# A change to a kernel

A Trainium2 kernel in raw Bass. Each change is traced through the code before it is run; then its result is given, and at the end why.

## The inputs

From the reference program:

~~~python
D_MODEL = 1024
BATCH = 1
SEQ = 4096
DEPTH = 1
DEC_BATCH = 8
DEC_SEQ = 4
PAST_LEN = 4096
PAGE_SIZE = 128
D_MIX = D_MODEL
POOL_W = D_MIX // 2
POOL_WINDOWS = (2, 4, 8, 16)
POOL_GROUPS = len(POOL_WINDOWS)
POOL_GC = POOL_W // POOL_GROUPS
POOL_HIST = max(POOL_WINDOWS) - 1
ATTN_W = D_MIX - POOL_W
HEAD_DIM = 64
N_HEADS = ATTN_W // HEAD_DIM
D_IN = 2 * POOL_W + 4 * ATTN_W + N_HEADS
Q_BLOCK = 128
EPS = 1e-6
ATTN_SCALE = 1.0 / math.sqrt(HEAD_DIM)
kernel_name = "hymba_pool_fox_decode_step"
_drawn_inputs = setup_inputs
def setup_inputs(seed: int = 0) -> dict:
    key = jax.random.key(seed)
    ks = jax.random.split(key, 16)
    n_pages = PAST_LEN // PAGE_SIZE
    n_used = DEC_BATCH * n_pages
    n_phys = (5 * n_used) // 4
    x_prompt = jax.random.normal(ks[0], (BATCH, SEQ, D_MODEL), jnp.float32)
    x_sample = jax.random.normal(ks[1], (DEC_BATCH, DEC_SEQ, D_MODEL), jnp.float32)
    cache_k = jax.random.normal(ks[2], (DEPTH, n_phys, PAGE_SIZE, N_HEADS, HEAD_DIM), jnp.float32)
    cache_v = jax.random.normal(ks[3], (DEPTH, n_phys, PAGE_SIZE, N_HEADS, HEAD_DIM), jnp.float32)
    cache_logf = jax.nn.log_sigmoid(1.0 + jax.random.normal(ks[4], (DEPTH, n_phys, PAGE_SIZE, N_HEADS), jnp.float32))
    state_pool = jax.random.normal(ks[5], (DEPTH, DEC_BATCH, POOL_HIST, POOL_W), jnp.float32)
    page_table = jax.random.permutation(ks[6], n_phys)[:n_used].reshape(DEC_BATCH, n_pages).astype(jnp.int32)
    norm_w = 1.0 + 0.05 * jax.random.normal(ks[7], (DEPTH, D_MODEL), jnp.float32)
    w_in = jax.random.normal(ks[8], (DEPTH, D_MODEL, D_IN), jnp.float32) * D_MODEL ** -0.5
    b_forget = 1.0 + 0.5 * jax.random.normal(ks[9], (DEPTH, N_HEADS), jnp.float32)
    pool_w = jax.random.normal(ks[10], (DEPTH, POOL_GROUPS, POOL_GC, POOL_GC), jnp.float32) * POOL_GC ** -0.5
    pool_scale = 1.0 + 0.1 * jax.random.normal(ks[11], (DEPTH, POOL_W), jnp.float32)
    w_out = jax.random.normal(ks[12], (DEPTH, D_MIX, D_MODEL), jnp.float32) * D_MIX ** -0.5
    norm_f = 1.0 + 0.05 * jax.random.normal(ks[13], (D_MODEL,), jnp.float32)
    return {"x_prompt": x_prompt, "x_sample": x_sample, "cache_k": cache_k, "cache_v": cache_v,
            "cache_logf": cache_logf, "state_pool": state_pool, "page_table": page_table,
            "norm_w": norm_w, "w_in": w_in, "b_forget": b_forget, "pool_w": pool_w,
            "pool_scale": pool_scale, "w_out": w_out, "norm_f": norm_f}
def setup_inputs(seed=0):
    import zlib
    import numpy as np
    out = dict(_drawn_inputs(seed))
    spreads = {}
    factors = {}
    for name, (base, spread) in spreads.items():
        noise = np.random.default_rng([zlib.crc32(name.encode()), seed]).standard_normal(out[name].shape)
        drawn = base * np.exp(spread * noise) if base else spread * noise
        out[name] = __import__('jax').numpy.asarray(drawn.astype(out[name].dtype))
    for name, factor in factors.items():
        out[name] = (out[name] * factor).astype(out[name].dtype)
    return out
~~~

## The kernel

This version passes the check below. Parts that the changes do not touch are left out, as marked.

~~~python
from contextlib import ExitStack
import concourse.bass as bass
from concourse import mybir
F32 = mybir.dt.float32
F32R = mybir.dt.float32r
BF16 = mybir.dt.bfloat16
I32 = mybir.dt.int32
U32 = mybir.dt.uint32
ALU = mybir.AluOpType
ACT = mybir.ActivationFunctionType
AX_X = mybir.AxisListType.X
P = 128
# ... lines 13 to 20 left out
NT = SEQ // TILE
# ... lines 22 to 508 left out
                    for tk in K_TILES[t]:
                        if tk == 3:
                            pe.wait_ge(pool_const, 1)
                            pe.wait_ge(f_rows_ready, s + 1)
                            for n in range(TT):
                                last = nc.tensor.transpose(ft_ps[:, n], f_log[:, n * P:(n + 1) * P], keep["ident"][0:H, 0:H])
                            last.then_inc(f_turned, 1)
                        if tk == 0:
                            pe.wait_ge(qk_low, s * 2 * CH + 2 * CH)
                        pe.wait_ge(k_rows_evac, s * TT + (tk + 1))
                        for c in range(CH):
                            last = nc.tensor.transpose(kt_ps[:, tk % 2, c * P:(c + 1) * P], k_stage[:, c, tk * P:(tk + 1) * P], keep["ident"][:])
                        last.then_inc(k_turned, 1)
            with pe.Fori(0, NT - 1) as s:
                super_tile(s, True)
            super_tile(NT - 1, False)
class Count:
    def __init__(self, sem, per, credit=0):
        self.sem, self.per, self.credit = sem, per, credit
    def at(self, i, k):
        assert k + self.credit >= 1, (k, self.credit)
        return i * self.per + (k + self.credit)
FIRST_LOADS = 15
def first_keys(io, keep):
    one, both = keep["key_one"], keep["key_all"]
    loads = [(one[HD:HD + 1].bitcast(F32), io["const_rows"][0:1]),
             (one[HD + 5:HD + 7].bitcast(F32), io["const_rows"][1:2].to_broadcast([2, SEQ])),
             (one[HD + 1:HD + 5].bitcast(F32), io["f_rows"][0])]
    for c in range(4):
        cols = slice(c * SEQ // 4, (c + 1) * SEQ // 4)
        high, low = (io["k_parts"][f, 0, 0:HD, cols] for f in range(2))
        loads += [(one[0:HD, cols].bitcast(F32), high), (both[0:HD, cols].bitcast(F32), high), (both[HD:P, cols].bitcast(F32), low)]
    return loads
def first_weights(keep):
    lane = keep["gate_raw"][:]
    return [lane[:, c * 3 * W:(c + 1) * 3 * W] for c in range(2)]
def first_tokens(keep):
    return keep["gate_tokens"][:].rearrange("p (c t) -> p c t", c=KC)
def gate_columns(w_in, c):
    rows = w_in[c * P:(c + 1) * P]
    return ((slice(0, 2 * W), rows[:, U0:U0 + 2 * W]), (slice(2 * W, 3 * W), rows[:, GA0:GA0 + W]))
def first_mix(keep):
    return keep["mix_raw"][:].rearrange("p (n c t) -> p n c t", n=4, c=CH)
def mix_columns(io, at):
    return [src.rearrange("c p t -> p c t")[:, :, at] for src in (io["attn_t"][0], io["attn_t"][1], io["gate_t"], io["pool_t"])]
def phase_attend(nc, io, keep):
    NB = H * NT
    KCHUNK = 1024
    NKC = SEQ // KCHUNK
    AHEAD = 7
    LATE = 2
    QUADS = 3
    STEPS = 2 * QUADS
    RING = 2 * STEPS
    SUMS = 6
    BIAS0 = HD + 1
    KR = HD + 3
    MINUS = HD + 5
    KM = HD + 7
    SPREAD_READY = 5
    MASKS_READY = 9
    NO_MAX = -3.0e38
    def head(b):
        return b // NT
    def row(b):
        return b % NT
    quad_base = [sum(row(a) + 1 for a in range(b)) for b in range(NB + 1)]
    NQUAD = quad_base[NB]
    NSTEP = 2 * NQUAD
    block_of = [b for b in range(NB) for _ in range(row(b) + 1)]
    first_step = [2 * quad_base[b] for b in range(NB)]
    last_step = [2 * quad_base[b + 1] - 1 for b in range(NB)]
    unit_base = [TT * quad_base[b] for b in range(NB + 1)]
    NGROUP = NQUAD // QUADS
    start_group = [quad_base[b] // QUADS for b in range(NB)]
    end_group = [(quad_base[b + 1] - 1) // QUADS for b in range(NB)]
    def on_diagonal(n):
        return n + 1 == quad_base[block_of[n] + 1]
    def starting(g):
        return [b for b in range(NB) if start_group[b] == g]
# ... lines 589 to 595 stand in the diff
            units_by[g] = unit_base[starting(g + 1)[-1] + 1] + LATE
# ... lines 597 to 611 stand in the diff
        u = k - unit_base[b]
        return b, u // (row(b) + 1), u % (row(b) + 1)
    def summed_with_next(n):
        c = n - quad_base[block_of[n]]
        return c % 2 == 0 and c < row(block_of[n])
    kept = [n for n in range(NQUAD) if not summed_with_next(n)]
    def sum_slot(n):
        return SUMS if summed_with_next(n) else kept.index(n) % SUMS
    joins = [n for n in kept if kept.index(n) and block_of[kept[kept.index(n) - 1]] == block_of[n]]
    def joined_by(n):
        return len([q for q in joins if q <= n])
    def dens_after(g):
        return ending(g - 1) if g >= 1 else []
    bank_uses = [("unit", k) for k in range(EARLY)]
    for g in range(NGROUP):
        bank_uses += [("unit", k) for k in units_in(g)] + [("den", b) for b in dens_after(g)]
    bank_uses += [("den", b) for b in ending(NGROUP - 1)]
    bank_of = {use: n for n, use in enumerate(bank_uses)}
    first_unit_group = [next((g for g in range(NGROUP) if units_by[g] > unit_base[b]), NGROUP) for b in range(NB)]
    for b in range(AHEAD, NB):
        assert end_group[b - AHEAD] < first_unit_group[b], b
        assert end_group[b - AHEAD] < start_group[b]
    with ExitStack() as ctx:
        m = Alloc(nc, ctx, "at")
        k_all = [keep["key_all"], m.sb("k_all1", [P, SEQ], F32R)]
        k_one = [keep["key_one"], m.sb("k_one1", [P, SEQ], F32R)]
        v = m.sb("v", [P, 2, NBLK, HD])
        q_all = m.sb("q_all", [P, AHEAD, TILE], F32R)
        q_top = m.sb("q_top", [P, AHEAD, TILE], F32R)
        q_one = m.sb("q_one", [P, AHEAD, TILE], F32R)
        tri = m.sb("tri", [P, TILE])
        tri_t_raw = m.sb("tri_t_raw", [P, 2 * P])
        tri_t = m.sb("tri_t", [P, 2 * P], F32R)
        ident_r = m.sb("ident_r", [P, P], F32R)
        max_parts = m.sb("max_parts", [P, AHEAD, TT, NT])
        shift_w = m.sb("shift_w", [P, 2, TT, HD + 1], F32R)
        probs = m.sb("probs", [P, RING, 2, TILE])
        pair_sum = m.sb("pair_sum", [P, 2, TILE])
        quad_sum = m.sb("quad_sum", [P, SUMS + 1, TILE])
        den_out = m.sb("den_out", [P, 2, P])
        o_out = m.sb("o_out", [P, 2, TILE])
        base = m.sb("base", [P, H, NT])
        gap = m.sb("gap", [P, H, NT, NT])
        f_pre = m.sb("f_pre", [H, NT])
        f_spread = m.sb("f_spread", [H, H, NT])
        f_one = m.sb("f_one", [H, NT])
        st = m.ps("st", [P, 2, 2, TILE])
        o_ps = m.ps("o_ps", [P, 2, TILE])
        mx = m.ps("mx", [P, 2, TILE])
        setup = m.sem("setup")
        setup_pe = m.sem("setup_pe")
        rows_first = m.sem("rows_first")
        rows_later = m.sem("rows_later")
        tri_ready = m.sem("tri_ready")
        k_loaded = [[m.sem(f"k_loaded{i}_{c}") for c in range(NKC)] for i in range(2)]
        bias_loaded = [m.sem(f"bias_loaded{i}") for i in range(2)]
        v_loaded = [m.sem(f"v_loaded{i}") for i in range(2)]
        q_loaded = [m.sem(f"q_loaded{i}") for i in range(AHEAD)]
        bank_ready = m.sem("bank_ready")
        bank_done = m.sem("bank_done")
        shift_spread = m.sem("shift_spread")
        shift_copied = m.sem("shift_copied")
        shift_ready = m.sem("shift_ready")
        st_ready = m.sem("st_ready")
        exp_done = m.sem("exp_done")
        pv_done = m.sem("pv_done")
        summed = m.sem("summed")
        joined = m.sem("joined")
        sum_chain = m.sem("sum_chain")
        o_copied = m.sem("o_copied")
        o_stored = [m.sem(f"o_stored{i}") for i in range(2)]
        den_stored = [m.sem(f"den_stored{i}") for i in range(2)]
        v_rows = io["v_prompt"].rearrange("l b (g p) h d -> p (l b g) h d", p=P)
        block = ctx.enter_context(nc.Block())
        def load_q(eng, b):
            h, j, n = head(b), row(b), b % AHEAD
            if b >= AHEAD:
                eng.wait_ge(st_ready, last_step[b - AHEAD] + 1)
            rows, cols = slice(h % 2 * HD, (h % 2 + 1) * HD), slice(j * TILE, (j + 1) * TILE)
            high, low = (io["q_parts"][f, h // 2, rows, cols] for f in range(2))
# ... lines 692 to 697 left out
        def _(sp):
# ... lines 699 to 740 left out
            for g in range(NGROUP):
# ... lines 742 to 750 left out
                b = block_of[QUADS * g]
# ... lines 752 to 758 left out
            for b in ending(NGROUP - 1):
                store_o(b)
            for b in ending(NGROUP - 2) + ending(NGROUP - 1):
# ... lines 762 to 766 left out
        def _(pool):
# ... lines 768 to 775 left out
            def end(n, last):
                if n > quad_base[block_of[n]] and summed_with_next(n - 1):
# ... lines 778 to 780 left out
            def add_quad(n):
# ... lines 782 to 791 left out
                if n + 1 < quad_base[b + 1]:
# ... lines 793 to 805 left out
        def _(act):
# ... lines 807 to 815 left out
            def exps(s):
                n = s // 2
                b, c = block_of[n], n - quad_base[block_of[n]]
# ... lines 819 to 843 left out
            for g in range(NGROUP):
# ... lines 845 to 850 left out
            for b in ending(NGROUP - 1):
                copy_o(b)
        @block.vector
        def _(dve):
# ... lines 855 to 896 left out
            def join_after(g):
                for n in joins:
                    if n // QUADS == g - 1:
# ... lines 900 to 911 left out
            for g in range(NGROUP):
                units = units_in(g)
                needed = unit_base[starting(g + 1)[-1] + 1] if starting(g + 1) else 0
                for k in units:
# ... lines 916 to 919 left out
                for k in units:
# ... lines 921 to 925 left out
            join_after(NGROUP)
            for b in ending(NGROUP - 1):
                copy_den(b)
        @block.tensor
        def _(pe):
# ... lines 931 to 956 left out
            def scores(s, half):
                n = s // 2
                b, c = block_of[n], n - quad_base[block_of[n]]
# ... lines 960 to 979 left out
            def weigh(s):
                n = s // 2
                b, c = block_of[n], n - quad_base[block_of[n]]
# ... lines 983 to 995 left out
            def total(b):
                q = quad_base[b + 1] - 1
# ... lines 998 to 1014 left out
            for g in range(NGROUP):
                for k in units_after(g, 0):
                    unit(k)
                for place in range(2 * STEPS):
                    scores(STEPS * g + place // 2, place % 2)
                    for k in units_after(g, place + 1):
# ... lines 1021 to 1029 left out
            for b in ending(NGROUP - 1):
# ... lines 1031 to 1655 left out
    STEPS = NPAGE // PG
# ... lines 1657 to 1674 left out
        after = m.sb("after", [P, NPAGE])
# ... lines 1676 to 2132 left out
~~~

## The check

Each version is built for the chip and then run in the instruction-level simulator with its race detector on. The run must end, and the outputs must be finite and agree with the reference within bounds. A version can fail by a data race, a semaphore race, a deadlock, NaN or inf, wrong values, a read of memory that it has not written, or a refusal by the build. The simulator fills memory that was never written with NaN and refuses most reads of bytes that still belong to an earlier tile. The race detector takes semaphore waits and drains, with what follows from them, as order. Queue order serves between TensorE's matmuls and transposes, except in the row-tile case below; on another engine it does not order a compute instruction's write after an earlier compute instruction's read, whatever the distance. It also counts as data races, when nothing orders them, two engines on one PSUM bank and 32-partition quadrant, reads included; two matmuls from different row tiles of one tiling mode into one bank and quadrant; and two Pool instructions in which different Q7 cores both read or both write the same 16 partitions, the cores being counted from each operand's start partition. A wait on an engine's compute instruction covers its earlier compute instructions. Most reads of SBUF or PSUM bytes last written under another tensor's name are refused, padding included.

## Change 1, to the kernel above

~~~diff
--- before.py
+++ after.py
@@ -589,7 +589,7 @@
     def ending(g):
         return [b for b in range(NB) if end_group[b] == g]
     def most_units(g):
-        return 4 * QUADS if g >= quad_base[NT] // QUADS and any(on_diagonal(QUADS * g + i) for i in range(QUADS)) else 4 * QUADS + 1
+        return 4 * QUADS + 2
     units_by = [0] * NGROUP
     for g in reversed(range(NGROUP)):
         if starting(g + 1):
@@ -597,15 +597,19 @@
         if g + 1 < NGROUP:
             units_by[g] = max(units_by[g], units_by[g + 1] - most_units(g + 1))
         units_by[g] = min(units_by[g], unit_base[NB])
+    for g in range(1, NGROUP):
+        units_by[g] = max(units_by[g], units_by[g - 1])
     EARLY = unit_base[starting(0)[-1] + 1] + LATE
     assert EARLY >= unit_base[starting(0)[-1] + 1]
     def units_in(g):
         return range(units_by[g - 1] if g else EARLY, units_by[g])
     def units_after(g, place):
         units = units_in(g)
-        if len(units) > 2 * STEPS:
-            return units[place * len(units) // (2 * STEPS + 1):(place + 1) * len(units) // (2 * STEPS + 1)]
-        places = [1 + i * 2 * STEPS // len(units) for i in range(len(units))]
+        last = 2 * STEPS
+        spread = len(units) - LATE
+        if spread > last:
+            return units[place * len(units) // (last + 1):(place + 1) * len(units) // (last + 1)]
+        places = [1 + i * last // max(spread, 1) for i in range(spread)] + [last] * LATE
         return [k for k, p in zip(units, places) if p == place]
     def unit_at(k):
         b = block_of[k // TT]
~~~

### Trace

1. Hunks in order.
   - `most_units` becomes the constant 4*3+2 = 14 (it was 12 or 13), which changes the backward pass.
   - A forward maximum makes `units_by` non-decreasing. This feeds `units_in`, `bank_uses`/`bank_of` (the two `mx` banks), `first_unit_group` and the asserts.
   - `units_after` holds the last `LATE` = 2 units of a group for place 12. No tensor, shape, semaphore or operand is new.

2. Sizes. TILE is not printed, but `st`, `o_ps` and `mx` at 512 fp32 fill 4+2+2 banks. That suggests NT = 8, TT = 4, H = 8, NB = 64, NQUAD = 288, NGROUP = 96. Within a head `quad_base` is 0,1,3,6,10,15,21,28, and the next head begins at 36, which is 12 groups on. Start groups are 0,0,1,2,3,5,7,9.

3. Backward pass. The demands `unit_base[...] + LATE` for head 0 are 26, 42 and 62 at g = 0,1,2, then 86, 114 and 146 at g = 4,6,8. Head 1 asks 158, 170, 186 and 206 at g = 11..14, and 290 at g = 20.
   - With 14 per group, g = 0..8 gives 34, 48, 62, 76, 90, 104, 118, 132, 146.
   - g = 9 gives max(0, 206-70, 290-154) = 136, g = 10 gives 150, g = 11 gives 164.

4. Does 146 followed by 136 issue units twice? Without the new loop, `units_in(9)` would be empty and `units_in(10)` would be range(136,150), repeating 136..145. The added maximum lifts g = 9 to 146, so `units_in(9)` is empty and `units_in(10)` is 146..149. The same dip at g = 21 (280 after 290) is lifted too. No use is duplicated in `bank_of`.

5. Is the first join sound? `EARLY` = unit_base[2]+2 = 14 and units_by[0] = 34, so group 0 takes 14..33, which is 20 units, and group 1 starts at 34. No gap and no repeat.

6. The tail. The demand at g = 92 is 1154, capped to 1152. Groups 93..95 get 1152 through the maximum, so each range is empty. Group 91 ends at 1138, and group 92 holds the final 14. All 1152 units are covered. The cap that units 1150 and 1151 depend on is unchanged.

7. Does `units_after` lose or reorder a unit?
   - 20 units: spread 18 > 12, so the slices over 13 places cover all of them.
   - 14 units: spread 12, places 1..12 and then 12, 12, so three units sit at place 12.
   - 4 units (g = 10): spread 2, places 1, 7, 12, 12.
   - 0 units: `range(-2)` is empty and `zip` stops at once. With 1 or 2 units, the tail list places them at 12.
   The PE loop calls place 0 and `place + 1` = 1..12, so each unit is issued once and in order.

8. Can a later unit break the q-slot rotation? The assert needs `end_group[b - AHEAD] < first_unit_group[b]`.
   - b = 7: base 112, first in group 6, against end group 0.
   - b = 9: base 148, group 10, against 1.
   - b = 14: base 228, group 16, against end_group[7] = 11.
   - b = 15: base 256, group 18, against 12.
   Other heads shift both sides by 12. The assert holds, and the unchanged `eng.wait_ge(st_ready, last_step[b - AHEAD] + 1)` guards the slot.

9. Bank order. `bank_uses` lists a group's units and then its dens. Place 12 already held units before the change (12 units gave places 1..12), so totals have to follow that place already. PE and DVE both walk `units_in(g)` in order, so the turns on `mx` keep their numbers.

10. Could units bunched at place 12 deadlock against DVE? A unit may have to wait for its bank while DVE runs `join_after(g)`, whose quads satisfy `n // QUADS == g - 1`. The scores of that group are already issued on PE, so no printed wait points forward to group g+1. The bodies at 916-925 and 931-956 are left out. Starts in g+1 still find their needed units plus `LATE` issued by the end of g; g = 8 reaches 146 = 144+2 exactly for block 8 and beyond. Bunching costs PE stall time, not order.

11. Weighing. The schedule stays complete, monotone and ahead of its consumers. The riskiest point is the dip at group 9, closed by `units_by[g] = max(units_by[g], units_by[g - 1])`. Next is the place-12 bunch before the scores of a newly started block, closed by the demand of needed plus `LATE`. Hidden bodies leave a small residue. The forecast is a pass.

Verdict before the run: it passes the check (chance of passing: 85 in 100).

### Result

The version passed the check. It also gave the right result on a Trainium2 chip.

## Why change 1 passed

A near version deadlocked:

~~~text
DeadlockException: Deadlock detected!
simulate(): machine quiescent with 49 timeline(s) still parked — deadlock:
  core 0 I-12971: parked on SemWait { wait: SyncWait { sync_type: semaphore, id: 140, ant_name: Some("at_o_copied"), wait_mode: sem_ge_imm, wait_value: Some(7), wait_reg: None }, receive_overhead_ns: 0 }
  core 0 I-13851: parked on SemWait { wait: SyncWait { sync_type: semaphore, id: 135, ant_name: Some("at_exp_done"), wait_mode: sem_ge_imm, wait_value: Some(52), wait_reg: None }, receive_overhead_ns: 8 }
[cut]
~~~

From that version to this one:

~~~diff
--- before.py
+++ after.py
@@ -598,4 +598,6 @@
             units_by[g] = max(units_by[g], units_by[g + 1] - most_units(g + 1))
         units_by[g] = min(units_by[g], unit_base[NB])
+    for g in range(1, NGROUP):
+        units_by[g] = max(units_by[g], units_by[g - 1])
     EARLY = unit_base[starting(0)[-1] + 1] + LATE
     assert EARLY >= unit_base[starting(0)[-1] + 1]
~~~

Raising `most_units` to a flat 14 makes the backward pass lazier and opens a dip. At group 8 the demand for block 7 fixes `units_by` at 146, while group 9 gets only 206 - 70 = 136 and group 10 gets 150. Without the added loop, `units_in(9)` is empty and `units_in(10)` is range(136, 150), so units 136 to 145 are listed twice. `bank_of = {use: n for n, use in enumerate(bank_uses)}` keeps only the later place, so their first issue in group 8 is numbered with a turn from group 10.

The near run shows the result. Group 8 is steps 48 to 53, and a parked wait asks `at_exp_done` for 52. Another asks `at_o_copied` for 7, likely the copy of block 6, which ends in group 9. Neither message names the bank wait, whose lines are left out, so the exact cycle is likely.

`units_by[g] = max(units_by[g], units_by[g - 1])` lifts group 9 to 146, so group 10 takes 146 to 149 and every unit has one turn. The deciding rule is the code's own: `units_by` must never fall while units remain, because ranges and bank turns are built from it. The dip at group 21, 280 after 290, is closed alike.

The trace in hindsight. Steps 3 and 4 decided it: the dip 146 to 136 and its repeat 136..145 match the near version's stall. Step 9 is false in "the turns on `mx` keep their numbers": the den of block 0 follows the units of group 1, so its place moves from 55 in the earlier kernel to 48. Agreement holds because all engines use one new list. Step 10 is false in "exactly for block 8 and beyond": the 144 + 2 at group 8 is block 7's demand, the block starting in group 9. Steps 9 and 10 leaned on left-out bodies for the totals after place 12 and the waits behind the bunch; the passing run settles these doubts for this schedule.

To carry over. When a per-group cap in a backward scheduling pass is loosened, compute the boundaries around each fixed demand and check that they never fall, because a dip makes ranges repeat and lets a dictionary of turns overwrite the earlier entry.
